# A change to a kernel

A Trainium2 kernel in raw Bass. Each change is traced through the code before it is run; then its result is given, and at the end why.

## The inputs

From the reference program:

~~~python
D_MODEL = 1024
BATCH = 1
SEQ = 1024
DEPTH = 1
CHUNK = 64
LEFT_CHUNKS = 8
BAND = (LEFT_CHUNKS + 1) * CHUNK
ATT_HEADS = 8
ATT_HEAD_DIM = 64
ATT_WIDTH = ATT_HEADS * ATT_HEAD_DIM
MAX_REL_DIST = 128
SGU_CHUNK = 128
SGU_GROUPS = 4
SGU_WIDTH = 512
SGU_GROUP_DIM = SGU_WIDTH // SGU_GROUPS
N_BRANCHES = 2
IN_WIDTH = 3 * ATT_WIDTH + 2 * SGU_WIDTH + N_BRANCHES * D_MODEL
D_FF = -(-(8 * D_MODEL) // (3 * 256)) * 256
EPS = 1e-6
_first_inputs = first_inputs
_narrow_inputs = first_inputs
D_PLE = 256
M_HEADS = 4
M_HEAD_DIM = 128
M_WIDTH = M_HEADS * M_HEAD_DIM
M_CONV = 5
M_CHUNK = 64
N_GATE = 4 * M_HEADS
A_HEADS = 8
A_KV_HEADS = 2
A_HEAD_DIM = 64
A_WIDTH = A_HEADS * A_HEAD_DIM
A_KV_WIDTH = A_KV_HEADS * A_HEAD_DIM
A_GROUP = A_HEADS // A_KV_HEADS
WINDOW = 128
A_BLOCK = 128
MIX_WIDTH = M_WIDTH + A_WIDTH
IN_WIDTH_2 = 4 * M_WIDTH + N_GATE + A_WIDTH + 2 * A_KV_WIDTH
D_FF_2 = ((-(-8 * D_MODEL // 3) + 255) // 256) * 256
ALPHA = (2 * DEPTH) ** 0.25
KW = 16
def setup_inputs(seed=0):
    out = dict(first_inputs(seed))
    for name, value in second_inputs(seed + 1).items():
        if name != "x":
            out[name + "_2"] = value
    for name, value in third_inputs(seed + 2).items():
        if name != "x":
            out[name + "_3"] = value
    return out
def setup_inputs(seed=0):
    import zlib
    import numpy as np
    out = dict(_drawn_inputs(seed))
    spreads = {}
    factors = {'conv_b_2': 35.832}
    for name, (base, spread) in spreads.items():
        noise = np.random.default_rng([zlib.crc32(name.encode()), seed]).standard_normal(out[name].shape)
        drawn = base * np.exp(spread * noise) if base else spread * noise
        out[name] = __import__('jax').numpy.asarray(drawn.astype(out[name].dtype))
    for name, factor in factors.items():
        out[name] = (out[name] * factor).astype(out[name].dtype)
    return out
~~~

## The kernel

This version passes the check below. Parts that the changes do not touch are left out, as marked.

~~~python
from contextlib import ExitStack, contextmanager
import numpy as np
import concourse.bass as bass
from concourse import mybir
F32 = mybir.dt.float32
F32R = mybir.dt.float32r
ALU = mybir.AluOpType
ACT = mybir.ActivationFunctionType
P = 128
TOK = 1024
HALF = 512
D = 1024
KT = D // P
# ... lines 14 to 28 left out
    def next(self, name):
        self.base[name] = self.base.get(name, 0) + 1
        return self.count(name)
# ... lines 32 to 40 left out
        first, turn, block = dict(self.base), self.turn, self.block
# ... lines 42 to 93 left out
HEADS = 8
HEAD_PAIRS = HEADS // 2
# ... lines 96 to 111 left out
CONV_TILES = 4
# ... lines 113 to 121 left out
    first = max(0, p - 4)
    return first * P, (p + 1 - first) * P, ATT_BIAS_1 - (p + 1 - first) * P
def keys_2(p):
    first, last = max(0, p - 1), min(TT - 1, p + 1)
# ... lines 126 to 130 left out
def mixer_program(nc, x_t, blocks, n_blocks, params, consts, bias_1, bias_2, bias_3, sgu_rows, sgu_w, p_t,
                  out_t):
    with ExitStack() as ctx:
# ... lines 134 to 137 left out
        w_hi = at("w_hi", 8, [P, 2, 8, P], F32R)
        w_lo = at("w_lo", 16, [P, 2, 8, P], F32R)
# ... lines 140 to 170 left out
        gate = at("gate", 184, [P, 2, TOK])
# ... lines 172 to 215 left out
        before = at("before", 191.25, [64, TT])
# ... lines 217 to 246 left out
        near_hi = at("near_hi", 176.625, [P, TOK], F32R)
        near_lo = at("near_lo", 180.625, [P, TOK], F32R)
# ... lines 249 to 260 left out
        y_root = at("y_root", 40, [P, CONV_TILES, TOK])
        g_hi = at("g_hi", 56, [P, CONV_TILES, TOK], F32R)
        g_lo = at("g_lo", 72, [P, CONV_TILES, TOK], F32R)
# ... lines 264 to 269 left out
        acc_all = ctx.enter_context(nc.psum_tensor("acc", [P, 4 * TOK], F32))
        acc = [acc_all[:, s * TOK:(s + 1) * TOK] for s in range(2)]
# ... lines 272 to 276 left out
        hi_split, w_split, w_used = sem("hi_split"), sem("w_split"), sem("w_used")
        acc_full = [sem("acc_full0"), sem("acc_full1")]
# ... lines 279 to 282 left out
        rows_ready, hi_ready, lo_ready = sem("rows_ready"), sem("hi_ready"), sem("lo_ready")
        squared, square_used = sem("squared"), sem("square_used")
# ... lines 285 to 290 left out
        var_ready, std_ready, ln_ready = sem("var_ready"), sem("std_ready"), sem("ln_ready")
# ... lines 292 to 319 left out
        def claim(e, t):
            s = t.turn % 2
            if t.some(f"acc{s}"):
                e.wait_ge(acc_free[s], t.count(f"acc{s}"))
            return s
        def await_acc(e, t):
            s = t.turn % 2
            e.wait_ge(acc_full[s], t.next(f"acc{s}"))
            t.turn += 1
            return s
        def pass_acc(t, turns=1):
            for _ in range(turns):
                t.next(f"acc{t.turn % 2}")
                t.turn += 1
# ... lines 334 to 336 left out
        def take_block(pe, t):
            pe.wait_ge(w_split, t.next("block"))
            t.block += 1
            return (t.block - 1) % 2
        def take_turn(pe, t):
            t.next(f"acc{t.turn % 2}")
            t.turn += 1
        def product(pe, t, pieces, fresh, parts_from=None, begun=None):
            s = claim(pe, t)
            last = len(pieces) - 1
            for n, (slot, tile, hi, lo) in enumerate(pieces):
                if parts_from is not None:
                    pe.wait_ge(lo_ready, parts_from + n + 1)
                for m, (w, part) in enumerate(((w_hi, hi), (w_hi, lo), (w_lo, hi))):
                    for half in range(2):
                        c = slice(half * HALF, (half + 1) * HALF)
                        ins = pe.matmul(acc[s][:, c], w[:, slot, tile, :], part[:, c],
                                        start=(n == 0 and m == 0), stop=(n == last and m == 2))
                        if fresh and n == 0 and m == 0 and half == 0:
                            ins.then_inc(w_used, 1)
                        elif begun is not None and n == 0 and m == 0 and half == 0:
                            ins.then_inc(half_used, begun)
            ins.then_inc(acc_full[s], 1)
            t.next(f"acc{s}")
            t.turn += 1
# ... lines 362 to 364 left out
        def block_part(pe, t, slot, s, first, after):
            for k in range(first, after):
                for m, (w, part) in enumerate(((w_hi, x_hi), (w_hi, x_lo), (w_lo, x_hi))):
                    for half in range(2):
# ... lines 369 to 371 left out
                        if k == 0 and m == 0 and half == 0:
                            ins.then_inc(w_used, 1)
            if after == KT:
                ins.then_inc(acc_full[s], 1)
        def release_next(pe):
            pe.matmul(acc_all[:, 2 * TOK:2 * TOK + P], mean_w[:, :], ident[:, :], start=True, stop=True).then_inc(w_used, 1)
        def feature_pair(pe, t, parts_from, beside=None, behind=KT - 1, released=False):
            slots, accs = [], []
# ... lines 380 to 383 left out
            def tile_of(b, k):
                for m, (w, part) in enumerate(((w_hi, x_hi), (w_hi, x_lo), (w_lo, x_hi))):
                    for half in range(2):
# ... lines 387 to 389 left out
                        if (b, k, m, half) == (1, KT - 1 - PAIR_LAG, 0, 0) or not released and (b, k, m, half) == (0, 0, 0, 0):
                            ins.then_inc(w_used, 1)
                if k == KT - 1:
                    ins.then_inc(acc_full[accs[b]], 1)
# ... lines 394 to 404 left out
        def skip_block(pe, t):
            slot, s = take_block(pe, t), claim(pe, t)
            pe.matmul(acc[s][:, 0:P], w_hi[:, slot, 0, :], x_hi[:, 0, 0:P], start=True, stop=True).then_inc(w_used, 1)
        def turn_tiles(pe, t, source):
# ... lines 409 to 411 left out
            ins.then_inc(acc_full[s], 1)
            take_turn(pe, t)
        def row_block(pe, t, operands, release=True):
            n = len(operands)
            for _ in range(n):
                slot = take_block(pe, t)
                for j in range(KT // n):
                    product(pe, t, [(slot, j * n + k, hi, lo) for k, (hi, lo) in enumerate(operands)],
                            release and j == 0)
        def sum_squares(pe, t, tiles=KT, weights=None):
            s = claim(pe, t)
            for k in range(tiles):
                pe.wait_ge(squared, t.next("squared"))
# ... lines 425 to 430 left out
            ins.then_inc(acc_full[s], 1)
            t.next(f"acc{s}")
            t.turn += 1
        def split_hi(act, t, source, hi):
            act.activation(hi, source, ACT.Copy).then_inc(hi_ready, 1)
            t.next("hi_ready")
        def split_lo(dve, t, source, hi, lo, offset=None):
            dve.wait_ge(hi_ready, t.next("hi_ready"))
# ... lines 439 to 444 left out
        def mean_of_sum(pe, t):
# ... lines 446 to 450 left out
            ins.then_inc(acc_full[s], 1)
# ... lines 452 to 455 left out
        def release_blocks(pe, t, n):
            s = claim(pe, t)
            pe.matmul(acc[s][:, 0:P], mean_w[:, :], ident[:, :], start=True, stop=True).then_inc(w_used, n)
# ... lines 459 to 523 left out
        def inverse_root(act, ch, out, source, eps, scale=1.0):
# ... lines 525 to 527 left out
        def squares(act, t, k, source, offset=0.0):
            if k >= 2:
                act.wait_ge(square_used, t.next("square_used"))
            act.activation(square[:, k % 2, :], source, ACT.Square, bias=offset).then_inc(squared, 1)
        def square_to_sum(act, t, k):
# ... lines 533 to 536 left out
            act.activation(square[:, k % 2, :], h[:, k, :], ACT.Square).then_inc(squared, 1)
            if k == KT - 1:
                t.next("square_used")
        def norm_scalar(act, t, ch, mode, centre=False, rows=False, eps="eps6", beta=None,
# ... lines 541 to 557 left out
            elif not summed:
                if not rows and t.some("acc0"):
                    await_all_taken(act, t)
                    act.wait_ge(hi_ready, t.count("hi_ready"))
# ... lines 562 to 575 left out
            for k in range(KT):
# ... lines 577 to 581 left out
                if mode == "hold":
                    squares(act, t, k, row, col(beta, k))
                    if k % 2 == 0:
                        act.activation(h[:, k, :], row, ACT.Identity, bias=col(beta, k)).then_inc(hi_ready, 1)
# ... lines 586 to 597 left out
                else:
                    act.activation(x_hi[:, k, :], row, ACT.Identity, bias=col(beta, k)).then_inc(hi_ready, 1)
# ... lines 600 to 605 left out
        def sum_tiles(dve, t, ch, centre, rows):
            for k in range(KT + 1):
# ... lines 608 to 613 left out
                if not centre:
                    dve.wait_ge(squared, t.next("squared"))
# ... lines 616 to 634 left out
        def norm_vector(dve, t, ch, mode, gain, centre=False, rows=False, summed=False, beta=None, beside=None):
# ... lines 636 to 650 left out
            for k in range(KT + 1):
                if k < KT:
                    if k >= 2 and k % 2 == 0 and mode == "hold":
                        dve.wait_ge(hi_ready, t.next("hi_ready"))
# ... lines 655 to 663 left out
                if k >= 1 and mode == "hold":
# ... lines 665 to 667 left out
                    if k % 2 == 0:
                        dve.wait_ge(squared, made)
# ... lines 670 to 680 left out
            if mode == "hold":
                dve.wait_ge(hi_ready, t.next("hi_ready"))
# ... lines 683 to 689 left out
        def await_parts(pe, t, n):
            for _ in range(n):
                t.next("hi_ready")
                t.next("lo_ready")
            pe.wait_ge(lo_ready, t.count("lo_ready"))
# ... lines 695 to 699 left out
        def att_tensor(pe, t, a, keys, next_block=True, joint=False, sink=0, beside=None, idle=(0, 0), values=0):
# ... lines 701 to 704 left out
            def score(p):
                first, count, _ = keys(p)
                if joint:
# ... lines 708 to 713 left out
                    ins.then_inc(acc_full[s], 1)
# ... lines 715 to 719 left out
                for c0 in range(0, count, 512):
                    c1 = min(count, c0 + 512)
                    for side in range(2):
                        ins = pe.matmul(acc[slots[side]][:, c0:c1], a.q_t[rows_of(side), p * P:(p + 1) * P],
                                        a.k_t[rows_of(side), first + c0:first + c1], start=True, stop=True)
                        if c1 == count:
                            ins.then_inc(acc_full[slots[side]], 1)
# ... lines 727 to 743 left out
            def weigh_values(p):
                first, count, _ = keys(p)
# ... lines 746 to 784 left out
        def joint_vector(dve, t, ch, a, keys, limits, sink):
            def take_scores(p):
                _, count, bias_at = keys(p)
# ... lines 788 to 811 left out
        def att_vector(dve, t, ch, a, keys):
            def take_scores(p):
                _, count, bias_at = keys(p)
                slots = [await_acc(dve, t) for _ in range(2)]
# ... lines 816 to 838 left out
        def att_scalar(act, t, ch, a, keys, joint=False, sink=0, bias=None, by_columns=False, behind_scores=None, behind_first=None):
# ... lines 840 to 899 left out
        def add_row(dve, t, j):
            s = await_acc(dve, t)
            dve.tensor_tensor(h[:, j, :], h[:, j, :], acc[s], ALU.add).then_inc(acc_free[s], 1)
        def add_rows(dve, t, ch):
            for j in range(KT):
                add_row(dve, t, j)
# ... lines 906 to 1078 left out
        def sgu_tensor(pe, t):
# ... lines 1080 to 1091 left out
            for g in range(SGU_TILES):
# ... lines 1093 to 1098 left out
                ins.then_inc(acc_full[s], 1)
# ... lines 1100 to 1102 left out
            await_parts(pe, t, SGU_TILES)
# ... lines 1104 to 1116 left out
        def make_gate(dve, t, branch):
            s = await_acc(dve, t)
            dve.tensor_tensor(gate[:, 1, :] if branch else GATE, acc[s], first_root[:, :], ALU.mult).then_inc(acc_free[s], 1)
        def sgu_scalar(act, t, ch):
# ... lines 1121 to 1133 left out
            act.activation(small[:, 24:32], small[:, 32:48].rearrange("p (n two) -> p n two", two=2)[:, :, 1],
                           ACT.Sqrt, bias=col("eps6")).then_inc(std_ready, 1)
# ... lines 1136 to 1157 left out
        def sgu_vector(dve, t, ch):
# ... lines 1159 to 1174 left out
            dve.wait_ge(std_ready, 1)
# ... lines 1176 to 1209 left out
        def merge_rows_tensor(pe, t, hi, lo):
            await_parts(pe, t, 1)
# ... lines 1212 to 1232 left out
        def merge_vector(dve, t, ch):
            for branch in range(2):
# ... lines 1235 to 1238 left out
                dve.tensor_tensor(gate[:, branch, :], gate[:, branch, :], acc[s], ALU.mult).then_inc(acc_free[s], 1)
            for s in range(2):
                dve.wait_ge(acc_free[s], t.count(f"acc{s}"))
            dve.tensor_tensor(gate[:, 0, :], gate[:, 0, :], gate[:, 1, :], ALU.add).then_inc(rows_ready, 1)
# ... lines 1243 to 1288 left out
        def mixed_pair(pe, t, first, made, products=PRODUCT_OF):
# ... lines 1290 to 1307 left out
        def half_rows(pe, t, first, operands, begin=0):
            for half in range(begin, 4):
                pe.wait_ge(half_split, t.next("half"))
                for j in range(2):
# ... lines 1312 to 1319 left out
                    ins.then_inc(acc_full[s], 1)
                    take_turn(pe, t)
        def mixed_step(pe, t, first, made):
            mixed_pair(pe, t, first, made)
            await_parts(pe, t, 2)
# ... lines 1325 to 1337 left out
        def last_rows(pe, t, operands):
# ... lines 1339 to 1351 left out
            for c in (slice(0, HALF), slice(HALF, TOK)):
                t.next("hi_ready")
                pe.wait_ge(lo_ready, t.next("lo_ready"))
                for j, s in enumerate(slots):
                    for m, (w, part) in enumerate(((w_hi, 0), (w_hi, 1), (w_lo, 0))):
                        ins = pe.matmul(acc[s][:, c], half_tile(w, 0, 2 * j + 1), operands[1][part][:, c], start=False, stop=(m == 2))
                    if c.start:
                        ins.then_inc(acc_full[s], 1)
# ... lines 1360 to 1391 left out
        def mixed_pair_scalar(act, t, p, free, follow, gate, in_front=None, beside=None, late=None,
                              snaps_free=None, behind=None, behind_snap=None):
# ... lines 1394 to 1441 left out
        def mixed_step_scalar(act, t, p, follow, alpha, in_front=None, beside=None, late=None, behind_snap=None):
# ... lines 1443 to 1445 left out
            def gate():
                silu_gate(act, t, alpha)
# ... lines 1448 to 1479 left out
        MIXED_STEP_SCALAR = dict(acc0=4, acc1=4, used=STEP_HALVES, raw=3, first=2, sum=8, prod=14, join=8, hid_made=2,
                                 hi_ready=2, lo_ready=2)
# ... lines 1482 to 1551 left out
        def ple_pair_scalar(act, t, n):
            def gate():
                act.wait_ge(joined, t.ahead("join", 2))
                act.activation(act_g[:, :], act_g[:, :], ACT.Sigmoid, scale=1.0 / ALPHA).then_inc(gate_taken, 1)
# ... lines 1556 to 1559 left out
            def load(pair):
                first = 2 * (pair % 2)
                act.dma_start(ple_in[:, first:first + 2, :], ple_dram[:, 2 * pair:2 * pair + 2, :]).then_inc(ple_loaded[pair % 2], 16)
# ... lines 1563 to 1596 left out
        def join_pair(dve, t, ch, alpha, last=False):
# ... lines 1598 to 1641 left out
        def mixed_step_vector(dve, t, ch, alpha, last=False):
# ... lines 1643 to 1723 left out
        def ple_pair_vector(dve, t, ch, n):
# ... lines 1725 to 1756 left out
            ch.link(ins) if n < HEAD_PAIRS - 1 else ins.then_inc(sum_ready, 1)
        def ffn_tensor(pe, t, raw=False, gate_ahead=False):
# ... lines 1759 to 1766 left out
            with t.loop(FFN_PAIRS - 1, acc0=6, acc1=6, block=6, hi_ready=2, lo_ready=2):
                feature_block(pe, t)
                await_parts(pe, t, 2)
# ... lines 1770 to 1776 left out
            await_parts(pe, t, 2)
            row_block(pe, t, [(hid_hi[:, k, :], hid_lo[:, k, :]) for k in range(2)])
        def raw_norm_scalar(act, t, ch, gain, root, rows, eps="eps6", ahead=None):
            for k in range(KT):
# ... lines 1781 to 1786 left out
                act.activation(x_hi[:, k, :], h[:, k, :], ACT.Identity, scale=col(gain, k)).then_inc(hi_ready, 1)
                t.next("hi_ready")
                t.next("lo_ready")
                act.activation(raw_squares[:, k, :], h[:, k, :], ACT.Square).then_inc(squared, 1)
# ... lines 1791 to 1819 left out
        def ffn_scalar(act, t, ch, raw=False):
# ... lines 1821 to 1823 left out
        def raw_norm_vector(dve, t, ch, gain, rows, ahead=None, mixed=False):
            def lower(k):
                dve.wait_ge(hi_ready, t.next("hi_ready"))
# ... lines 1827 to 1830 left out
            def sum_square(k):
                if k == 1:
                    t.next("squared")
                dve.wait_ge(squared, t.next("squared"))
# ... lines 1835 to 1894 left out
        def gates_tensor(pe, t):
# ... lines 1896 to 1909 left out
            ins.then_inc(acc_full[s], 1)
            take_turn(pe, t)
        def round_block(act, n):
            slot = n % 2
            act.wait_ge(w_used, n - PLAIN_2 - 2)
            act.wait_ge(raw_in[slot], (n // 2 + 1) * 16)
            act.activation(w_hi[:, slot, :, :].rearrange("p a b -> p (a b)"), raw[:, slot, :], ACT.Copy).then_inc(hi_split, 1)
# ... lines 1917 to 2060 left out
        def mix_rows(pe, t):
            await_parts(pe, t, 1)
# ... lines 2063 to 2069 left out
        def head_tensor(pe, t, head):
            def turn_keys_and_values():
                for _ in range(2):
# ... lines 2073 to 2081 left out
            def carry_states():
                pe.wait_ge(k_made, head + 1)
                pe.wait_ge(v_made, head + 1)
                for j in range(TT - 1):
# ... lines 2086 to 2088 left out
                    for way, n in enumerate((j, TT - 1 - j)):
# ... lines 2090 to 2092 left out
            def own_scores():
                s = claim(pe, t)
                for n in range(TT):
                    c = slice(n * P, (n + 1) * P)
                    ins = pe.matmul(acc[s][:, c], conv_out[:, 1, c], conv_out[:, 0, c], start=True, stop=True)
                ins.then_inc(acc_full[s], 1)
# ... lines 2099 to 2101 left out
            def outputs(p):
                if p >= 2:
                    pe.wait_ge(num_free, t.count("num") - 1)
                for i in (2 * p, 2 * p + 1):
                    c = slice(i * P, (i + 1) * P)
# ... lines 2107 to 2126 left out
            slot, s = take_block(pe, t), claim(pe, t)
            take_turn(pe, t)
# ... lines 2129 to 2139 left out
        def head_scalar(act, t, ch, head):
            def conv_silu(head, part):
                if part == 0:
                    act.wait_ge(head_ready, head + 1)
                act.wait_ge(conv_summed, 2 * head + part + 1)
                act.activation(conv_out[:, part, :], conv_out[:, part, :], ACT.Silu,
                               bias=head_par[:, TAPS + part * (TAPS + 1):TAPS + 1 + part * (TAPS + 1)])\
# ... lines 2147 to 2157 left out
            def own_weights():
                for way in range(2):
                    act.wait_ge(args_ready, 2 * head + way + 1)
                    for n in range(TT):
                        c = slice(n * P, (n + 1) * P)
# ... lines 2163 to 2197 left out
        def split_mix(act, t):
            for _ in range(TT // 2):
# ... lines 2200 to 2209 left out
        def head_vector(dve, t, ch, head, taken):
            def chunks(x):
                return x.rearrange("p (n c) -> p n c", c=P)
            if head:
# ... lines 2214 to 2217 left out
                add_rows(dve, t, ch)
# ... lines 2219 to 2243 left out
            for j in range(TT - 1):
# ... lines 2245 to 2248 left out
                for way, (n, to) in enumerate(((j, j + 1), (TT - 1 - j, TT - 2 - j))):
# ... lines 2250 to 2327 left out
        def window_tensor(pe, t):
# ... lines 2329 to 2331 left out
            for n in range(HEAD_PAIRS):
                if n:
                    await_parts(pe, t, 1)
                    row_block(pe, t, [(att2_hi[:, :], att2_lo[:, :])])
                else:
                    await_all_taken(pe, t)
                if n < HEAD_PAIRS - 1:
                    att_tensor(pe, t, local, keys_2, joint=True, sink=1)
            release_blocks(pe, t, 1)
            await_parts(pe, t, 2)
            slot = take_block(pe, t)
# ... lines 2343 to 2345 left out
            await_parts(pe, t, 1)
            row_block(pe, t, [(att2_hi[:, :], att2_lo[:, :])], release=False)
# ... lines 2348 to 2351 left out
        def window_scalar(act, t, ch):
# ... lines 2353 to 2355 left out
            for n in range(HEAD_PAIRS):
                act.dma_start(local.bias[:, :, 0:3 * P], bias_2[n]).then_inc(bias_in, 16)
                taken = pass_input(t)
                if n == HEAD_PAIRS - 1:
# ... lines 2360 to 2370 left out
        def window_vector(dve, t, ch):
# ... lines 2372 to 2377 left out
            add_rows(dve, t, ch)
            ch.link(dve.tensor_scalar(small[:, 40:48], par[:, COL["sink"]:COL["sink"] + 8], -1.0, None, ALU.mult))
            ch.sync()
            for n in range(HEAD_PAIRS):
                if n:
                    take_queries()
                    for j in range(KT):
                        add_row(dve, t, j)
                        if n == HEAD_PAIRS - 1 and j == 3:
# ... lines 2387 to 2414 left out
        def ple_vector(dve, t, ch):
            first_gate = pass_input(t)
            add_rows(dve, t, ch)
# ... lines 2418 to 2434 left out
        def glu_tensor(pe, t):
            before = expect_parts(t, KT)
            feature_pair(pe, t, before, released=True)
            for j in range(2, 2 * CONV_TILES):
                feature_block(pe, t)
        def glu_scalar(act, t, ch):
            act.dma_start(group_w[:, :], consts[:, 4 * P:5 * P]).then_inc(group_in, 16)
            for j in range(CONV_TILES):
# ... lines 2443 to 2448 left out
        def conv_taps(dve, ch, first, after):
            for i in range(first, after):
# ... lines 2451 to 2459 left out
                if i == CONV_TILES * CONV_TAPS - 1:
# ... lines 2461 to 2463 left out
        def glu_vector(dve, t, ch):
            ch.reset()
            ch.link(dve.memset(conv_slots[:, 1:CONV_TILES + 1, 0:REACH], 0.0))
            ch.link(dve.memset(conv_slots[:, 1:CONV_TILES + 1, REACH + TOK:TOK + 2 * REACH], 0.0))
            ch.sync()
            for j in range(CONV_TILES):
# ... lines 2470 to 2477 left out
                if j < CONV_TILES - 1:
                    conv_taps(dve, ch, j * TAPS_BY_GLU, (j + 1) * TAPS_BY_GLU)
        def group_sums(pe, t, use, last, squares_of, squares_made):
            pe.wait_ge(group_in, 16)
            pe.wait_ge(squared, squares_made)
            if last is not None:
                pe.wait_ge(stat_free, last + 1)
            bank = STAT[use[1]]
            for half in range(2):
                c = slice(half * HALF, (half + 1) * HALF)
                ins = pe.matmul(bank[:, c], group_w[:, :], squares_of[:, c], start=True, stop=True)
            ins.then_inc(stat_full, 1)
        def near_rows(pe, t):
            await_parts(pe, t, 1)
            row_block(pe, t, [(near_hi[:, :], near_lo[:, :])])
        def near_tensor(pe, t):
            feature_block(pe, t)
            for n in range(HEAD_PAIRS):
                if n:
                    group_sums(pe, t, (n - 1, 0), n - 2 if n > 1 else None, near_square[:, :], t.next("squared"))
# ... lines 2498 to 2501 left out
                if n:
                    near_rows(pe, t)
                att_tensor(pe, t, near, keys_3, joint=True)
        def conv_tensor(pe, t):
            last_near = t.next("squared")
            pe.wait_ge(conv_done, 1)
            pe.wait_ge(stat_free, 3)
            for k in range(CONV_TILES):
                for half in range(2):
                    c = slice(half * HALF, (half + 1) * HALF)
                    ins = pe.matmul(STAT[0][:, c], mean_w[:, :], conv_slots[:, k, c],
                                    start=(k == 0), stop=(k == CONV_TILES - 1))
            ins.then_inc(stat_full, 1)
            slot, s = take_block(pe, t), claim(pe, t)
            take_turn(pe, t)
            block_part(pe, t, slot, s, 0, 4)
            for k in range(CONV_TILES):
                pe.wait_ge(squared, t.next("squared"))
                for half in range(2):
                    c = slice(half * HALF, (half + 1) * HALF)
                    ins = pe.matmul(STAT[1][:, c], mean_w[:, :], conv_square[:, k % 2, c],
                                    start=(k == 0), stop=(k == CONV_TILES - 1))
                if k < CONV_TILES - 1:
                    ins.then_inc(square_used, 1)
            ins.then_inc(stat_full, 1)
            group_sums(pe, t, (5, 0), 3, near_square[:, :], last_near)
            block_part(pe, t, slot, s, 4, KT)
# ... lines 2529 to 2545 stand in the diff
                act.activation(dst, acc[s], func, scale=scale, bias=bias).then_inc(acc_free[s], 1)
            def take_by_columns(dst, func, scale=1.0, bias=0.0):
                s = await_acc(act, t)
                act.activation(dst.rearrange("p (c r) -> p c r", r=GRID_ROWS), columns(acc[s]), func, scale=scale,
                               bias=bias).then_inc(acc_free[s], 1)
            def load_bias(pair):
                act.dma_start(near.bias[:, :, :], bias_3[pair]).then_inc(bias_in, 16)
            own = COL["pairs"]
            ch.reset()
            ch.link(act.activation(q_bias[:, :], par[:, own:own + PAIR_PAR * HEAD_PAIRS:PAIR_PAR], ACT.Copy, scale=0.125))
            ch.sync()
            load_bias(0)
            for n in range(HEAD_PAIRS):
# ... lines 2559 to 2573 left out
                if n < HEAD_PAIRS - 1:
                    load_bias(n + 1)
                act.activation(near_square[:, :], near.total[:, :], ACT.Square).then_inc(squared, 1)
                ch.reset()
        def split_near(act, t):
            act.wait_ge(rows_ready, t.next("rows_ready"))
            split_hi(act, t, near.total[:, :], near_hi[:, :])
            t.next("lo_ready")
        def conv_scalar(act, t, ch):
# ... lines 2583 to 2585 left out
            def take_y(g):
# ... lines 2587 to 2589 left out
                act.activation(y_root[:, g, :], y_conv[:, g, :], ACT.Square).then_inc(squared, 1)
            def take_log(use, bank, out, eps="eps6", scale=1.0):
                act.wait_ge(stat_full, use + 1)
                act.activation(out, STAT[bank], ACT.Ln, bias=col(eps), scale=scale).then_inc(stat_free, 1)
            def take_root(use, out):
                act.wait_ge(stat_free, use + 1)
                return act.activation(out, out, ACT.Exp, scale=-0.5)
            def split_group(g):
                act.wait_ge(rows_ready, t.next("rows_ready"))
                split_hi(act, t, y_conv[:, g, :], g_hi[:, g, :])
                t.next("lo_ready")
            take_z(0)
            for k in range(CONV_TILES):
                act.wait_ge(centred, t.next("centred")) if k < CONV_TILES - 1 else act.wait_ge(stat_free, 4)
                if k >= 2:
                    act.wait_ge(square_used, t.next("square_used"))
                act.activation(conv_square[:, k % 2, :], conv_slots[:, k, 0:TOK], ACT.Square).then_inc(squared, 1)
            t.next("square_used")
            root_tables(act)
            take_log(4, 1, conv_rstd[:, :], scale=2.0)
            take_log(5, 0, near_square[:, :])
            take_root(4, conv_rstd[:, :]).then_inc(std_ready, 1)
            take_root(5, near_square[:, :]).then_inc(std_ready, 1)
            take_z(1)
            for k in range(CONV_TILES):
                row = conv_slots[:, k, 0:TOK]
                act.wait_ge(rows_ready, t.next("rows_ready"))
                ch.link(act.activation(row, row, ACT.Silu, bias=col("cln_b", k)))
                ch.sync()
                split_hi(act, t, row, c_hi[k])
                t.next("lo_ready")
            take_z(2)
            split_near(act, t)
            take_z(3)
# ... lines 2624 to 2641 stand in the diff
        def gate_group(dve, ch, t, y, root, gain, z):
            ch.link(dve.scalar_tensor_tensor(out=y, in0=y, scalar=gain, in1=root, op0=ALU.mult, op1=ALU.mult))
            ch.sync()
            dve.tensor_tensor(y, y, z, ALU.mult).then_inc(rows_ready, 1)
        def near_vector(dve, t, ch):
            ch.link(dve.memset(small[:, 60:61], 3e38))
            conv_taps(dve, ch, (CONV_TILES - 1) * TAPS_BY_GLU, TAPS_EARLY)
            for n in range(HEAD_PAIRS):
                if n:
                    done = TAPS_EARLY + (n - 1) * TAPS_BY_NEAR
                    conv_taps(dve, ch, done, done + 12)
                    t.next("squared")
# ... lines 2654 to 2656 left out
                    split_lo(dve, t, near.total[:, :], near_hi[:, :], near_lo[:, :])
                    conv_taps(dve, ch, done + 12, done + TAPS_BY_NEAR)
                    pass_acc(t, 5)
                    add_rows(dve, t, ch)
# ... lines 2661 to 2665 left out
        def conv_vector(dve, t, ch):
            for _ in range(2 * CONV_TILES + 1):
                t.next("squared")
            for _ in range(CONV_TILES - 1):
                t.next("square_used")
            dve.wait_ge(stat_full, 4)
            for k in range(CONV_TILES):
                row = conv_slots[:, k, 0:TOK]
                ins = dve.scalar_tensor_tensor(out=row, in0=STAT[0], scalar=-2.0, in1=row, op0=ALU.mult, op1=ALU.add)
                ins.then_inc(centred if k < CONV_TILES - 1 else stat_free, 1)
            pass_acc(t, CONV_TILES)
            dve.wait_ge(std_ready, 2)
            for k in range(CONV_TILES + 1):
                if k < CONV_TILES:
                    row = conv_slots[:, k, 0:TOK]
                    dve.scalar_tensor_tensor(out=row, in0=row, scalar=col("cln_g", k), in1=conv_rstd[:, :],
                                             op0=ALU.mult, op1=ALU.mult).then_inc(rows_ready, 1)
                if k >= 1:
                    split_lo(dve, t, conv_slots[:, k - 1, 0:TOK], c_hi[k - 1], c_lo[:, k - 1, 0:TOK])
            dve.wait_ge(std_ready, 3)
            gate_group(dve, ch, t, near.total[:, :], near_square[:, :],
                       col("pairs", PAIR_PAR * (HEAD_PAIRS - 1) + 4), z_att[:, :])
            split_lo(dve, t, near.total[:, :], near_hi[:, :], near_lo[:, :])
            def gate(g):
                dve.wait_ge(std_ready, 4 + g)
# ... lines 2691 to 2711 stand in the diff
            sp.dma_start(raw[:, 1, :], blocks[1]).then_inc(raw_in[1], 16)
            def load(slot, n):
                sp.dma_start(raw[:, slot, :], blocks[bass.ds(n, 1)].rearrange("a p n -> p (a n)"))\
                  .then_inc(raw_in[slot], 16)
            def load_first(slot, n):
                sp.dma_start(raw[:, slot, 0:HALF], blocks[bass.ds(n, 1)].rearrange("a p n -> p (a n)")[:, 0:HALF])\
                  .then_inc(first_in, 16)
            def load_second(slot, n):
                sp.dma_start(raw[:, slot, HALF:TOK], blocks[bass.ds(n, 1)].rearrange("a p n -> p (a n)")[:, HALF:TOK])\
# ... lines 2721 to 2790 left out
        def _(pool):
# ... lines 2792 to 2797 left out
            def plain_high(slot):
                hi = w_hi[:, slot, :, :].rearrange("p a b -> p (a b)")
                pool.tensor_tensor(hi, raw[:, slot, :], nothing, ALU.add).then_inc(hi_split, 1)
            def plain_low(slot):
                hi, lo = (w[:, slot, :, :].rearrange("p a b -> p (a b)") for w in (w_hi, w_lo))
# ... lines 2803 to 2807 left out
            def low_half(first, j, source, made):
                at_ = (first + j) % 4
                pool.wait_ge(high_made, made + (j + 1))
                pool.tensor_tensor(half_tile_range(w_lo, at_), halves(source), half_tile_range(w_hi, at_).bitcast(F32),
# ... lines 2812 to 2831 left out
            def split_rows(p, n2_loaded, n1_loaded, made, used):
                for half in range(4):
# ... lines 2834 to 2838 left out
                    pool.tensor_tensor(half_tile_range(w_hi, at_), source, nothing[:, 0:HALF].rearrange("p (a b) -> p a b", b=P),
                                       ALU.add).then_inc(row_hi, 1)
                    pool.wait_ge(row_hi, made + (half + 1))
                    pool.tensor_tensor(half_tile_range(w_lo, at_), source, half_tile_range(w_hi, at_).bitcast(F32),
# ... lines 2843 to 2848 left out
            def split_blocks(first, after, unsplit, begun):
                for n in range(first, first + first % 2):
                    pool.wait_ge(w_used, n - unsplit - begun)
                    split_plain(n % 2, n // 2 + 1, n + 1 - unsplit)
                with pool.Fori((first + 1) // 2, after // 2) as i:
                    for slot in range(2):
                        pool.wait_ge(w_used, 2 * i + (slot - unsplit - begun))
                        split_plain(slot, i + 1, 2 * i + (slot + 1 - unsplit))
                for n in range(after - after % 2, after):
                    pool.wait_ge(w_used, n - unsplit - begun)
                    split_plain(n % 2, n // 2 + 1, n + 1 - unsplit)
            def split_first(n, used, unsplit, begun):
                pool.wait_ge(half_used, used)
                split_plain(n % 2, n // 2 + 1, n + 1 - unsplit)
                pool.wait_ge(w_used, n + 1 - unsplit - begun)
# ... lines 2864 to 2888 left out
            for pair in range(2):
                n, m = BEHIND_2 - 4 + 2 * pair, 2 * STEPS + 1
                split_pair(1, n // 2 + 1, (n + 1) // 2 + 1, HALVES_0 + PRODUCTS * (2 * m + pair), SUMS_0 + 4 * (2 * m + pair),
                           HALVES_2 + STEP_HALVES + PRODUCTS * pair)
# ... lines 2893 to 2895 left out
        def _(pe):
# ... lines 2897 to 2914 left out
        def _(act):
# ... lines 2916 to 2945 left out
        def _(dve):
# ... lines 2947 to 2970 left out
def row_blocks(w, k, n=1):
    parts = w[k * P:(k + n) * P].reshape(n, P, KT, P).transpose(1, 2, 0, 3)
    return [parts[:, g * (KT // n):(g + 1) * (KT // n)].reshape(P, KT, P) for g in range(n)]
def ffn_blocks(w_in, w_out, ahead=()):
    hidden = w_in.shape[1] // 2 // P
    for i in range(hidden // 2 + 1):
        columns = [c for k in (2 * i, 2 * i + 1) if k < hidden for c in (k, hidden + k)]
        rows = row_blocks(w_out, 2 * i - 2, 2) if i else []
        if not columns:
            yield from ahead
        yield from [column_block(w_in, c) for c in columns[:1]] + rows + [column_block(w_in, c) for c in columns[1:]]
def mixed_ffn_blocks(w_in, w_out, ahead=()):
# ... lines 2983 to 2986 left out
    for k in range(2, hidden):
        yield column_block(w_in, k)
        yield column_block(w_in, hidden + k)
        if k % 2 == 0:
            yield from row_blocks(w_out, k - 2, 2)
    yield from ahead
    yield from row_blocks(w_out, hidden - 2, 2)
def first_blocks(w_in, w_br_att, w_br_sgu, w_out, w_ffn_in, w_ffn_out):
# ... lines 2995 to 2999 left out
    for hp in range(1, HEAD_PAIRS):
# ... lines 3001 to 3003 left out
    for hp in range(1, HEAD_PAIRS):
# ... lines 3005 to 3010 left out
    for n in range(KT + 1):
# ... lines 3012 to 3014 left out
        if n:
            yield from row_blocks(w_out, n - 1)
    yield from mixed_ffn_blocks(w_ffn_in, w_ffn_out)
# ... lines 3018 to 3022 left out
def second_blocks(w_in, w_out, w_ffn_in, w_ffn_out, w_ple_gate, w_ple_proj):
# ... lines 3024 to 3027 left out
    for head in range(M_HEADS):
        yield column_block(w_in, 8 + head)
        if head:
            yield from row_blocks(w_out, head - 1)
# ... lines 3032 to 3034 left out
        yield from (following[0], out_gate, following[1]) if head else (out_gate, *following)
    q_heads = w_in[:, a_q:a_k].reshape(D, 2, 4, 64)
    out_heads = w_out[512:].reshape(2, 4, 64, D)
    ple_blocks = row_blocks(w_ple_proj, 0, 2)
    for n in range(HEAD_PAIRS + 1):
        if n < HEAD_PAIRS:
            yield column_block(q_heads[:, :, n].reshape(D, P), 0)
        if n == 0:
            yield from row_blocks(w_out, M_HEADS - 1)
        if n == HEAD_PAIRS:
            yield ple_blocks[0]
        if n:
            yield from row_blocks(out_heads[:, n - 1].reshape(P, D), 0)
    yield ple_blocks[1]
    yield from mixed_ffn_blocks(w_ffn_in, w_ffn_out, [column_block(w_ple_gate, 1), column_block(w_ple_gate, 0)])
# ... lines 3050 to 3052 left out
def third_blocks(w_in, pw_w, w_out):
    for j in range(CONV_TILES):
        yield column_block(w_in, 4 + j)
        yield column_block(w_in, j)
    yield column_block(w_in, 20)
    for pair in range(HEAD_PAIRS):
        for group in (12, 16, 24):
            yield column_block(w_in, group + pair)
        if pair:
            yield from row_blocks(w_out, 4 + pair - 1)
        yield column_block(w_in, 21 + pair if pair < HEAD_PAIRS - 1 else 8)
    for j in range(1, CONV_TILES):
# ... lines 3065 to 3071 stand in the diff
    for p in (0, 1, TT - 1):
        first, count, at = BIAS_3[p]
        q, k = p * P + np.arange(P)[:, None], first + np.arange(count)[None, :]
        row, column, key_row, key_column = q % GRID_ROWS, q // GRID_ROWS, k % GRID_ROWS, k // GRID_ROWS
        row_start, column_start = np.clip(row - 4, 0, 8), np.clip(column - 8, 0, 48)
        seen = (key_row >= row_start) & (key_row < row_start + 8) \
            & (key_column >= column_start) & (key_column < column_start + 16)
        row_at, column_at = np.clip(key_row - row + 7, 0, 14), np.clip(key_column - column + 15, 0, 30)
        table[:, :, at:at + count] = np.where(seen, rpb[:, row_at, column_at], np.float32(NEG))
    return np.ascontiguousarray(table.reshape(HEAD_PAIRS, 2, P, N_BIAS_3).transpose(0, 2, 1, 3))
def window_bias():
# ... lines 3083 to 3086 left out
    return np.ascontiguousarray(table.reshape(2, HEAD_PAIRS, P, 3 * P).transpose(1, 2, 0, 3))
def per_feature(v):
    return np.asarray(v).reshape(-1, P).T
def banded_bias(rel_bias):
# ... lines 3091 to 3095 left out
    return np.ascontiguousarray(table.reshape(HEAD_PAIRS, 2, P, ATT_BIAS_1).transpose(0, 2, 1, 3))
_INS = ["x_t", "blocks", "params", "consts", "bias_1", "bias_2", "bias_3", "sgu_rows", "sgu_w", "p_t"]
def kernel(**inputs):
    import concourse.bacc as bacc
    from concourse.bass_utils import run_bass_kernel_spmd
    g = {name: np.asarray(a) for name, a in inputs.items()}
    stream = list(first_blocks(g["w_in"][0], g["w_br_att"][0], g["w_br_sgu"][0], g["w_out"][0],
# ... lines 3103 to 3106 left out
    if len(stream) % 2:
        stream.append(stream[-1])
# ... lines 3109 to 3123 left out
    put("sink", np.broadcast_to(g["attn_sink_2"][0].reshape(2, HEAD_PAIRS).T.reshape(1, HEADS), (P, HEADS)))
# ... lines 3125 to 3128 left out
    taps = g["dw_w_3"][0].reshape(CONV_TAPS, CONV_TILES, P).transpose(2, 1, 0)
# ... lines 3130 to 3159 left out
~~~

## The check

Each version is built for the chip and then run in the instruction-level simulator with its race detector on. The run must end, and the outputs must be finite and agree with the reference within bounds. A version can fail by a data race, a semaphore race, a deadlock, NaN or inf, wrong values, a read of memory that it has not written, or a refusal by the build. The simulator fills memory that was never written with NaN and refuses most reads of bytes that still belong to an earlier tile. The race detector takes semaphore waits and drains, with what follows from them, as order. Queue order serves between TensorE's matmuls and transposes, except in the row-tile case below; on another engine it does not order a compute instruction's write after an earlier compute instruction's read, whatever the distance. It also counts as data races, when nothing orders them, two engines on one PSUM bank and 32-partition quadrant, reads included; two matmuls from different row tiles of one tiling mode into one bank and quadrant; and two Pool instructions in which different Q7 cores both read or both write the same 16 partitions, the cores being counted from each operand's start partition. A wait on an engine's compute instruction covers its earlier compute instructions. Most reads of SBUF or PSUM bytes last written under another tensor's name are refused, padding included.

## Change 1, to the kernel above

~~~diff
--- before.py
+++ after.py
@@ -2529,17 +2529,50 @@
             feature_block(pe, t)
             feature_block(pe, t)
             await_parts(pe, t, CONV_TILES)
-            for b in range(CONV_TILES // 2):
+            def pointwise():
                 slot = take_block(pe, t)
                 for o in range(2):
-                    g = 2 * b + o
                     product(pe, t, [(slot, 4 * o + k, c_hi[k], c_lo[:, k, 0:TOK]) for k in range(4)], o == 0)
-                    if g:
-                        group_sums(pe, t, (5 + g, g % 2), 3 + g, y_root[:, g - 1, :], t.next("squared"))
-            group_sums(pe, t, (9, 0), 7, y_root[:, 3, :], t.next("squared"))
-            near_rows(pe, t)
-            await_parts(pe, t, CONV_TILES)
-            row_block(pe, t, [(g_hi[:, k, :], g_lo[:, k, :]) for k in range(CONV_TILES)])
+            def sums_of(g):
+                group_sums(pe, t, (6 + g, (g + 1) % 2), 4 + g, y_root[:, g, :], t.next("squared"))
+            pointwise()
+            sums_of(0)
+            await_parts(pe, t, 1)
+            slot = take_block(pe, t)
+            for j in range(KT):
+                product(pe, t, [(slot, j, near_hi[:, :], near_lo[:, :])], j == 0)
+                if j == 1:
+                    sums_of(1)
+            pointwise()
+            sums_of(2)
+            sums_of(3)
+            rows_by_groups(pe, t)
+            for _ in range(CONV_TILES - 1):
+                slot = take_block(pe, t)
+                for j in range(2):
+                    product(pe, t, [(slot, CONV_TILES * j + k, g_hi[:, k, :], g_lo[:, k, :]) for k in range(CONV_TILES)], j == 0)
+        def rows_by_groups(pe, t):
+            slot, accs = take_block(pe, t), []
+            for j in range(2):
+                accs.append(claim(pe, t))
+                take_turn(pe, t)
+            for first in range(0, CONV_TILES, 2):
+                ready = []
+                for k in (first, first + 1):
+                    t.next("hi_ready")
+                    ready.append(t.next("lo_ready"))
+                for k, j in ((first, 0), (first, 1), (first + 1, 0), (first + 1, 1)):
+                    if j == 0:
+                        pe.wait_ge(lo_ready, ready[k - first])
+                    for m, (w, part) in enumerate(((w_hi, g_hi), (w_hi, g_lo), (w_lo, g_hi))):
+                        for half in range(2):
+                            c = slice(half * HALF, (half + 1) * HALF)
+                            ins = pe.matmul(acc[accs[j]][:, c], w[:, slot, CONV_TILES * j + k, :], part[:, k, c],
+                                            start=(k == 0 and m == 0), stop=(k == CONV_TILES - 1 and m == 2))
+                            if (k, j, m, half) == (0, 0, 0, 0):
+                                ins.then_inc(w_used, 1)
+                    if k == CONV_TILES - 1:
+                        ins.then_inc(acc_full[accs[j]], 1)
         def near_scalar(act, t, ch):
             def take(dst, func, scale=1.0, bias=0.0):
                 s = await_acc(act, t)
@@ -2624,18 +2657,17 @@
             take_y(0)
             take_y(1)
             root_tables(act)
-            take_log(6, 1, y_root[:, 0, :])
+            for g in range(2):
+                take_log(6 + g, 1 - g, y_root[:, g, :])
+                take_root(6 + g, y_root[:, g, :]).then_inc(std_ready, 1)
+            pass_acc(t, KT)
+            split_group(0)
+            split_group(1)
             take_y(2)
-            take_log(7, 0, y_root[:, 1, :])
-            take_root(6, y_root[:, 0, :]).then_inc(std_ready, 1)
-            take_root(7, y_root[:, 1, :]).then_inc(std_ready, 1)
             take_y(3)
-            split_group(0)
-            take_log(8, 1, y_root[:, 2, :])
-            split_group(1)
-            take_log(9, 0, y_root[:, 3, :])
-            take_root(8, y_root[:, 2, :]).then_inc(std_ready, 1)
-            take_root(9, y_root[:, 3, :]).then_inc(std_ready, 1)
+            for g in range(2, CONV_TILES):
+                take_log(6 + g, (g + 1) % 2, y_root[:, g, :])
+                take_root(6 + g, y_root[:, g, :]).then_inc(std_ready, 1)
             split_group(2)
             split_group(3)
             pass_acc(t, KT)
@@ -2691,21 +2723,14 @@
                 gate_group(dve, ch, t, y_conv[:, g, :], y_root[:, g, :], col("gn_conv", g), z_conv[g])
             def part(g):
                 split_lo(dve, t, y_conv[:, g, :], g_hi[:, g, :], g_lo[:, g, :])
-            pass_acc(t, CONV_TILES)
-            gate(0)
-            gate(1)
-            part(0)
-            part(1)
-            for j in range(3):
-                add_row(dve, t, j)
-            gate(2)
-            add_row(dve, t, 3)
-            gate(3)
-            part(2)
-            add_row(dve, t, 4)
-            part(3)
-            for j in range(5, KT):
-                add_row(dve, t, j)
+            pass_acc(t, 2)
+            add_rows(dve, t, ch)
+            for pair in (0, 2):
+                gate(pair)
+                gate(pair + 1)
+                part(pair)
+                part(pair + 1)
+            pass_acc(t, 2)
         @block.sync
         def _(sp):
             sp.dma_start(raw[:, 0, :], blocks[0]).then_inc(raw_in[0], 16)
@@ -3065,7 +3090,8 @@
         yield column_block(w_in, 8 + j)
     for b in range(2):
         yield pw_w[:, 2 * b * P:(2 * b + 2) * P].reshape(4, P, 2, P).transpose(1, 2, 0, 3).reshape(P, KT, P)
-    yield from row_blocks(w_out, 4 + HEAD_PAIRS - 1)
+        if b == 0:
+            yield from row_blocks(w_out, 4 + HEAD_PAIRS - 1)
     yield from row_blocks(w_out, 0, 4)
 def near_bias(rpb):
     table = np.full((HEADS, P, N_BIAS_3), NEG, np.float32)
~~~

### Trace

1. Hunks in order.
- Hunk 1 (`conv_tensor`): `pointwise()` and `sums_of(g)` replace the loop. The near rows move between the two pointwise blocks. `rows_by_groups` and three more blocks replace `row_block`. It touches `acc[0..1]`, `STAT[0..1]`, `squared`, `stat_free`, `stat_full`, `lo_ready`, `w_used`, `acc_full`.
- Hunk 2 (`conv_scalar`): logs and roots come in pairs. A new `pass_acc(t, KT)` and `split_group(0)`, `split_group(1)` now precede `take_y(2)`, `take_y(3)`.
- Hunk 3 (`conv_vector`): `pass_acc(t, 2)`, `add_rows`, gates and parts by pairs, `pass_acc(t, 2)`.
- Hunk 4 (`third_blocks`): the near row block is yielded after pointwise block 0.

2. Weight stream. The new order is pw0, near rows, pw1, four g blocks. TensorE takes `pointwise()`, the near block, `pointwise()`, one block in `rows_by_groups`, and three in the loop. That is 7 blocks, each releasing `w_used` once (`o == 0`, `j == 0`, `(0, 0, 0, 0)`, `j == 0`). In `row_blocks(w_out, 0, 4)` a block holds tile `j * 4 + k`, which `CONV_TILES * j + k` matches. Stream and consumer agree.

3. Accumulator turns on TensorE, counted from the first pointwise product as turn 0: y0 = 0, y1 = 1, near rows = 2..9, y2 = 10, y3 = 11, g rows = 12..19. The total is 20, as before.

4. Turns on ScalarE. It takes y0 and y1, passes 8, takes y2 and y3 at turns 10 and 11, then meets the trailing `pass_acc(t, KT)`. The total is 2 + 8 + 2 + 8 = 20. The old code had four takes and then the trailing `pass_acc(t, KT)`, and TensorE's old sequence had 4 + 8 + 8 = 20. So does ScalarE now count 8 too many? In the old code the printed lines cover 12 turns, and 8 more were passed after the printed `pass_acc` or by the caller. Hunk 2 adds `pass_acc(t, KT)` and removes none, and TensorE's total stays at 20. ScalarE's count therefore rises by 8 against a passing balance, unless nothing on ScalarE counts turns afterwards.

5. Resolving that count. The hunk `@@ -2624,18` covers old lines 2624 to 2641, and line 2642 is `def gate_group`. The printed `pass_acc(t, KT)` is thus the last line of `conv_scalar`. Old ScalarE left this function having counted 12 of 20 turns; new ScalarE has counted 20. VectorE's old count was 4 + 8 = 12, and its new count is 2 + 8 + 2 = 12, so the last 8 g rows are added by the caller. ScalarE's caller (lines 2916 to 2945) is left out. If it passes 8 turns for the g rows or runs a norm with `rows`, its `t.count("acc0")` and `t.count("acc1")` are now 4 too high each.

6. What follows on ScalarE? `norm_scalar` takes a `rows` flag, and `raw_norm_scalar` takes `rows` too. VectorE's counterparts (`sum_tiles(dve, t, ch, centre, rows)`) take the pending rows inside the norm. By symmetry with VectorE's 12, ScalarE's old 12 left the final 8 turns to the following stage. With 20 counted here, that stage would count turns 20..27. Any `await_acc` or `await_all_taken` there asks for an `acc_full` or `acc_free` value up to 4 above what is ever reached. Whether that stage waits on those counts on ScalarE, or whether it exists at all in that form, is in lines left out. `third_blocks` ends with the g rows, so this is the last use of the accumulators by weight blocks; a final norm may still use `sum_squares`, which claims an accumulator that ScalarE awaits. The suspicion stays open: a wait for a count never reached.

7. VectorE turns. `pass_acc(t, 2)` skips y0 and y1, `add_rows` takes turns 2..9 and frees them, and the closing `pass_acc(t, 2)` skips 10 and 11. No `await_acc` lies between, so the late pass is harmless.

8. Stat banks. `sums_of(g)` uses bank `(g + 1) % 2` = 1, 0, 1, 0 and waits `stat_free >= 5 + g`. The old code for y_root[g-1] used bank `g % 2` and waited `4 + g`, which is the same mapping. `take_log(6 + g, 1 - g)` for g = 0, 1 reads banks 1, 0, and `(g + 1) % 2` for g = 2, 3 reads 1, 0. For `sums_of(2)`, bank 1 was last read by log 6, which raises `stat_free` to 7, and the wait is 7. For `sums_of(3)`, bank 0 was read by log 7, value 8, and the wait is 8. `take_root(use)` waits `stat_free >= use + 1`, its own log. Banks are guarded.

9. Deadlock walk through the changed region.
- `sums_of(0)` needs the square of y0, which ScalarE makes after turn 0.
- `await_parts(pe, t, 1)` needs near lo, made by VectorE before `add_rows`. It depends on `split_near`, which precedes `take_y(0)`.
- Turns 2 and 3 need y0 and y1 taken. `sums_of(1)` follows turn 3, and log 7 follows it.
- Turns 4..9 need VectorE's adds, which wait only on `acc_full`.
- Turns 10 and 11 need adds 8 and 9. `gate(0)` needs `std_ready >= 4` and `gate(1)` needs 5, both given by roots 6 and 7.
- ScalarE runs `split_group(0)`, `split_group(1)`, then `take_y(2)`, `take_y(3)`. TensorE waits in `sums_of(2)` for that square, and the gates do not need TensorE past turn 9.
- `rows_by_groups` claims both slots after the takes of y2 and y3, then waits for `lo_ready` per group. `gate(2)` needs root 8, which follows `sums_of(2)`.
No cycle exists among these lines.

10. Counter order. `squared` increments still come as y0, y1, y2, y3, matching the four `t.next("squared")`. `rows_ready`, `hi_ready` and `lo_ready` run near, g0, g1, g2, g3 on every engine. `rows_by_groups` advances `hi_ready` and `lo_ready` four times each.

11. PSUM groups in `rows_by_groups`. `acc[0]` and `acc[1]` are each 1024 fp32, two banks, so each half is its own bank. `start` is set at `k == 0 and m == 0` for each half and each j. The Trainium skill, "PSUM — Partial Sum Buffer", states that such a flag clears only the bank holding the output, so the interleaved groups stay independent.

12. Aliasing. `g_hi` at 56 and `g_lo` at 72 are now first written before y2 and y3 are computed, while `pointwise()` for block 1 still reads `c_hi` and `c_lo`. Do they share bytes? `split_group(0)` waits on `gate(0)`, which follows add 9 only. Products 10 and 11 are not ordered before it. The addresses of `c_hi`, `c_lo` and `conv_slots` are left out. In the old order `split_group(0)` followed `take_y(3)`, which ordered it after every read of `c_hi`; that cover is gone. `y_root` at 40 was already written during those reads.

13. Weighing. Two risks remain, both resting partly on lines left out. The ScalarE turn count rises by 8 with no printed compensation, which would give a hang, though it may be inert if ScalarE awaits no accumulator afterwards. The write `split_hi(act, t, y_conv[:, g, :], g_hi[:, g, :])` lost its order after products 10 and 11, and it comes earlier in the run; in a layout of hand-placed overlapping offsets this is a write against TensorE reads with no wait. The forecast is a data race on `g_hi` or `g_lo` against `c_hi` or `c_lo`, with a hang or a pass behind it.

Verdict before the run: it fails with a data race (chance of passing: 36 in 100).

### Result

The version deadlocked.

~~~text
DeadlockException: Deadlock detected!
simulate(): machine quiescent with 42 timeline(s) still parked — deadlock:
  core 0 I-11264: parked on SemWait { wait: SyncWait { sync_type: semaphore, id: 108, ant_name: Some("acc_free1"), wait_mode: sem_ge_imm, wait_value: Some(294), wait_reg: None }, receive_overhead_ns: 29 }
  core 0 I-11
~~~

## Trying a fix

Steps 4 to 6 found it: the closing `pass_acc(t, KT)` in `conv_scalar` counts the near rows again. The excess of 4 per slot likely starves a later wait, leaving `acc_free1` short of 294; the cut message names no engine. Drop that duplicate; the earlier pass must stay.

~~~diff
--- before.py
+++ after.py
@@ -2671,5 +2671,4 @@
             split_group(2)
             split_group(3)
-            pass_acc(t, KT)
         def gate_group(dve, ch, t, y, root, gain, z):
             ch.link(dve.scalar_tensor_tensor(out=y, in0=y, scalar=gain, in1=root, op0=ALU.mult, op1=ALU.mult))
~~~

ScalarE again leaves `conv_scalar` at 2 + 8 + 2 = 12 turns, as before the change and as VectorE does, so the left-out stage that accounts for the last 8 rows should start at the right count. The pass that remains still places y2 and y3 at turns 10 and 11. The open risk is step 12: the early `g_hi` and `g_lo` writes may share bytes with `c_hi` or `c_lo`. A pass is more likely than not. Chance of passing: 68 in 100.

The patched version passed the check.

The run confirms that dropping the duplicate ends the hang, and the race detector reports nothing on the early `g_hi` and `g_lo` writes; the patched version was not run on a chip. It does not show which engine was parked or which left-out stage counts the last 8 rows; the try inferred both the starved wait ("likely") and that stage ("should") from lines left out. The patch cures the fault, adds no order, and keeps all the reordering of the change.

## Why change 1 failed

The rule comes from the code: each engine keeps its own `t`, from which its wait values are computed, so TensorE, ScalarE and VectorE must each have counted every earlier accumulator turn once by their next use of the count. Before the change, one skip of `KT` turns stood for the near rows. The miscounted waits are in the program itself, so a chip would hang too (not run); the Trainium skill, "Debugging Trainium Hangs", lists unsatisfiable semaphore waits as a cause of hangs.

The trace in hindsight. Steps 4 to 6 counted correctly, but step 6 stopped at "The suspicion stays open", and step 13 discounted it: "it may be inert if ScalarE awaits no accumulator afterwards". That condition was left unchecked. A skip only advances counters, so the old closing one has a purpose only if ScalarE uses them later. `norm_scalar` has a candidate use in `await_all_taken(act, t)`, under `if not rows and t.some("acc0")`; whether that branch runs after `conv_scalar` is in lines left out.

Step 13 ranked step 12 above it, although step 12 rested on an overlap of `g_hi` or `g_lo` with `c_hi` or `c_lo` that no printed address shows. The patched version keeps `split_group(0)` before `take_y(2)` and passed, so the forecast race was not reported and the buffers likely do not overlap.

To carry over. When a change reorders accumulator turns in a kernel whose engines compute wait values from private counters, total each engine's turns over the changed functions, before and after. A skip that is added without removing the one it replaces shifts every later accumulator wait on that engine, so look for such a wait before ranking the fault below a race that needs an unseen overlap.
